# A change to a kernel

A Trainium2 kernel in Tile. Each change is traced through the code before it is run; then its result is given, and at the end why.

## The inputs

From the reference program:

~~~python
D_MODEL = 1024
BATCH = 1
SEQ = 1024
DEPTH = 1
N_SB_HEADS = 8
SB_HEAD_DIM = 64
SB_WIDTH = N_SB_HEADS * SB_HEAD_DIM
POOL_WINDOWS = (2, 4, 8, 16)
N_POOL_GROUPS = len(POOL_WINDOWS)
POOL_GROUP_DIM = 128
POOL_WIDTH = N_POOL_GROUPS * POOL_GROUP_DIM
MIX_WIDTH = SB_WIDTH + POOL_WIDTH
IN_PROJ_WIDTH = 3 * SB_WIDTH + POOL_WIDTH
Q_BLOCK = 128
N_EXPERT_GROUPS = 4
EXPERTS_PER_GROUP = 4
N_EXPERTS = N_EXPERT_GROUPS * EXPERTS_PER_GROUP
TOP_K_IN_GROUP = 2
EXPERT_HIDDEN = 512
DEEPNORM_ALPHA = (2.0 * DEPTH) ** 0.25
DEEPNORM_BETA = (8.0 * DEPTH) ** -0.25
LN_EPS = 1e-5
N_MOD = 6
kernel_name = "hybrid_stickbreak_pool_hmoe_deepnorm_adaln"
_drawn_inputs = setup_inputs
def setup_inputs(seed: int = 0) -> dict:
    key = jax.random.key(seed)
    ks = jax.random.split(key, 20)
    f32 = jnp.float32
    n = lambda k, shape, s: jax.random.normal(k, shape, f32) * s
    d = D_MODEL
    w_in = n(ks[4], (DEPTH, d, IN_PROJ_WIDTH), d ** -0.5)
    v_cols = jnp.zeros((IN_PROJ_WIDTH,), f32).at[2 * SB_WIDTH:3 * SB_WIDTH].set(1.0)
    w_in = w_in * (1.0 + (DEEPNORM_BETA - 1.0) * v_cols)
    return {
        "x": n(ks[0], (BATCH, SEQ, d), 1.0),
        "c": n(ks[1], (BATCH, d), 1.0),
        "w_ada": n(ks[2], (DEPTH, d, N_MOD * d), 0.1 * d ** -0.5),
        "b_ada": n(ks[3], (DEPTH, N_MOD * d), 0.01),
        "w_in": w_in,
        "w_pool": n(ks[5], (DEPTH, N_POOL_GROUPS, POOL_GROUP_DIM, POOL_GROUP_DIM), POOL_GROUP_DIM ** -0.5),
        "pool_scale": 1.0 + n(ks[6], (DEPTH, POOL_WIDTH), 0.05),
        "w_out": n(ks[7], (DEPTH, MIX_WIDTH, d), DEEPNORM_BETA * MIX_WIDTH ** -0.5),
        "ln1_g": 1.0 + n(ks[8], (DEPTH, d), 0.02),
        "ln1_b": n(ks[9], (DEPTH, d), 0.02),
        "w_router_group": n(ks[10], (DEPTH, d, N_EXPERT_GROUPS), d ** -0.5),
        "b_router_group": n(ks[11], (DEPTH, N_EXPERT_GROUPS), 0.01),
        "w_router_expert": n(ks[12], (DEPTH, d, N_EXPERTS), d ** -0.5),
        "b_router_expert": n(ks[13], (DEPTH, N_EXPERTS), 0.01),
        "w_gate": n(ks[14], (DEPTH, N_EXPERTS, d, EXPERT_HIDDEN), d ** -0.5),
        "w_up": n(ks[15], (DEPTH, N_EXPERTS, d, EXPERT_HIDDEN), DEEPNORM_BETA * d ** -0.5),
        "w_down": n(ks[16], (DEPTH, N_EXPERTS, EXPERT_HIDDEN, d), DEEPNORM_BETA * EXPERT_HIDDEN ** -0.5),
        "ln2_g": 1.0 + n(ks[17], (DEPTH, d), 0.02),
        "ln2_b": n(ks[18], (DEPTH, d), 0.02),
    }
def setup_inputs(seed=0):
    import zlib
    import numpy as np
    out = dict(_drawn_inputs(seed))
    spreads = {}
    factors = {'b_ada': 6.167,
     'pool_scale': 3.402,
     'ln1_g': 24.574,
     'ln1_b': 23.372,
     'b_router_group': 200.0,
     'b_router_expert': 200.0,
     'ln2_g': 23.757,
     'ln2_b': 23.998,
     'w_router_expert': 19.226,
     'w_router_group': 6.523,
     'w_gate': 5.814,
     'w_up': 5.431,
     'w_down': 5.434}
    for name, (base, spread) in spreads.items():
        noise = np.random.default_rng([zlib.crc32(name.encode()), seed]).standard_normal(out[name].shape)
        drawn = base * np.exp(spread * noise) if base else spread * noise
        out[name] = __import__('jax').numpy.asarray(drawn.astype(out[name].dtype))
    for name, factor in factors.items():
        out[name] = (out[name] * factor).astype(out[name].dtype)
    return out
~~~

## The kernel

This version passes the check below. Parts that the changes do not touch are left out, as marked.

~~~python
from contextlib import ExitStack
import numpy as np
import concourse.bass as bass
import concourse.tile as tile
from concourse import mybir
from concourse._compat import with_exitstack
F32 = mybir.dt.float32
F32R = mybir.dt.float32r
BF16 = mybir.dt.bfloat16
I32 = mybir.dt.int32
AF = mybir.ActivationFunctionType
OP = mybir.AluOpType
PSUM = bass.MemoryType.PSUM
DRAM = bass.MemoryType.DRAM
P = 128
S = 1024
D = 1024
NT = S // P
KC = D // P
HD = 64
HB = 64
QB = 32
QUARTER = tuple(slice(QB * q, QB * q + QB) for q in range(4))
PICK = (mybir.EngineType.Pool, lambda nc: nc.gpsimd)
HALF = (slice(0, HD), slice(HD, P))
TG = 2
NPAIR = 4
ALPHA = 2.0 ** 0.25
EPS = 1e-5
NE = 16
NCH = 24
GRP = 4
NG = NCH // GRP
NOTOK = 4096
NS = 2
ND = NE - NS
L2 = 1
L4 = 2
NB = 2
PY = 1
PT = 0.0
NFILL = 47
NSB = NFILL - 2
XN = "dppdpapp"
ADS = 1
XD = ()
SGD = 0
SGA = 1
WS = "vvvv"
PRE = 0
SPLIT = 800
NSP = 5
RB = 0
TB = 1
MT = 2
# ... lines 56 to 63 stand in the diff
ADA = (0, 2, 4, 6, 8, 11, 14, 17, 20)
AB = 6
WB = 3
XA0 = 4
WO = (4, 8)
WOP = (1, 3, 5, 7)
WL = (0, 0)
ULV = ()
# ... lines 72 to 79 stand in the diff
ORDERS = (UP, UP, DN, DN)
WINDOWS = (2, 4, 8, 16)
def row_bcast(ap, n, off=0):
    return bass.AP(tensor=ap.tensor, offset=ap.offset + off, ap=[[0, P], [1, n]])
@with_exitstack
def hybrid_layer(ctx: ExitStack, tc: tile.TileContext, x, c, w_ada, b_ada, w_qk, w_v, w_p, w_pool,
                 pool_scale, w_out, ln1_g, ln1_b, w_r, b_r, w_moe, ln2_g, ln2_b, eye, out):
    nc = tc.nc
    consts = ctx.enter_context(tc.tile_pool(name="consts", bufs=1))
    dram = ctx.enter_context(tc.tile_pool(name="dram", bufs=1, space=DRAM))
    pss = ExitStack()
    ps = pss.enter_context(tc.tile_pool(name="ps", bufs=2, space=PSUM))
    ybuf = dram.tile([S, D], F32, name="ybuf")
    u2d = dram.tile([S, D], F32, name="u2d")
    table = dram.tile([P * P, 2], F32, name="table")
    modrow = dram.tile([32, P], F32, name="modrow")
    nc.scalar.preload_act_table_set("sigmoid_and_others")
    diff = consts.tile([P, P], I32, name="diff")
    nc.gpsimd.iota(diff, pattern=[[1, P]], base=0, channel_multiplier=-1)
    ident = consts.tile([P, P], F32, name="ident")
    nc.sync.dma_start(ident, eye)
    tri = consts.tile([P, P], BF16, name="tri")
    nc.vector.tensor_scalar(tri, diff, 0.0, None, op0=OP.is_gt)
    maskb = consts.tile([P, P], BF16, name="maskb")
    nc.vector.tensor_scalar(maskb, tri, -1.0, 1.0e30, op0=OP.add, op1=OP.mult)
    identb = consts.tile([P, P], BF16, name="identb")
    nc.vector.tensor_scalar(identb, diff, 0.0, None, op0=OP.is_equal)
    zcol = consts.tile([P, 1], F32, name="zcol")
    nc.gpsimd.memset(zcol, 0.0)
    cnt_i = consts.tile([P, 16], I32, name="cnt_i")
# ... lines 110 to 113 left out
    sg = consts.tile([P, D], F32, name="sg")
    nhalf = consts.tile([P, 1], F32, name="nhalf")
    nc.gpsimd.memset(nhalf, -0.5)
    mod = consts.tile([P, 48], F32, name="mod")
# ... lines 118 to 121 left out
    def after(a, b, c=mybir.DependencyClass.NoSync):
        tc.add_manual_dep(b.ins, a.ins.name, mybir.DependencyInfo(c, mybir.DependencyReason.DATA), reason="order")
    def layer_norm_stats(src, st):
        bn = st.tile([P, 2, 6], F32, name="bn")
        for h in range(2):
            nc.vector.bn_stats(bn[:, h], src[:, h * 512:(h + 1) * 512])
        mv = st.tile([P, 2], F32, name="mv")
        nc.vector.bn_aggr(mv, bn.rearrange("p a b -> p (a b)"))
        rs = st.tile([P, 1], F32, name="rs")
        nc.vector.tensor_scalar(rs, mv[:, 1:2], EPS, None, op0=OP.add)
        nc.gpsimd.tensor_tensor(rs, rs, nhalf, op=OP.pow)
        return mv[:, 0:1], rs
    low, attn, ph = ExitStack(), ExitStack(), ExitStack()
    hold = ctx.enter_context(tc.tile_pool(name="hold", bufs=1))
    arena = hold.tile([P, 4, D], F32, name="arena")
    mixT = hold.tile([P, KC, S], F32, name="mixT")
    if True:
        up = ph.enter_context(tc.tile_pool(name="up", side="right", bufs=1))
        uh = up.tile([P, KC, S], F32R, name="uh")
        ul = up.tile([P, KC, S], F32R, name="ul")
        wi = ph.enter_context(tc.tile_pool(name="wi", side="right", bufs=2))
        sgl = [None]
        def load_w(src, raw=None, m="av"):
            raw_first = raw is not None
            if raw is None:
                raw = wi.tile([P, KC, P], F32, name="wraw", bufs=1)
            nc.sync.dma_start(raw, src)
            h = wi.tile([P, KC, P], F32R, name="wh")
            if m[0] == "a":
                ih = nc.scalar.activation(h, raw, AF.Copy)
                if raw_first and SGA:
                    after(sgl[0], ih)
            elif m[0] == "v":
                nc.vector.tensor_copy(h, raw)
            else:
                nc.gpsimd.tensor_copy(h, raw)
            l = wi.tile([P, KC, P], F32R, name="wl")
            (nc.vector if m[1] == "v" else nc.gpsimd).tensor_sub(l, raw, h)
            return h, l
        def evac_q(q):
            return lambda p, cs: nc.scalar.activation(q[:, cs], p, AF.Copy, scale=HD ** -0.5)
        def evac_k(k):
            return lambda p, cs: nc.scalar.activation(k[:, cs], p, AF.Copy)
        Q, K = {}, {}
        def new_q(cpair):
            qk = qk1 if cpair % 2 else qk0
            Q[cpair] = qk.tile([P, S], F32, name="q")
            return evac_q(Q[cpair])
        def new_k(cpair):
            qk = qk1 if cpair % 2 else qk0
            K[cpair] = qk.tile([P, S], F32, name="k")
            return evac_k(K[cpair])
        def ada(d, wt):
            nc.sync.dma_start(wt, w_ada[d])
            nc.vector.tensor_tensor_reduce(wt, wt, sg, 1.0, bada[:, d:d + 1], op0=OP.mult, op1=OP.add,
                                           accum_out=mod[:, d:d + 1])
        with ExitStack() as p1:
# ... lines 179 to 181 left out
            def v_mm(pv, i, k):
                ts = slice(i * P, (i + 1) * P)
# ... lines 184 to 186 left out
            def half_mm(k, n, zqk, pv):
                cs = slice(n * 512, (n + 1) * 512)
# ... lines 189 to 194 left out
            def modulate(k, n):
                cs = slice(n * 512, (n + 1) * 512)
                s1, h1 = mod[:, 8 + k:9 + k], mod[:, k:k + 1]
                nc.scalar.activation(uh[:, k, cs], xT[:, k, cs], AF.Identity, bias=h1, scale=s1)
                nc.vector.tensor_scalar(xT[:, k, cs], xT[:, k, cs], s1, h1, op0=OP.mult, op1=OP.add)
                (nc.vector if (k, n) in ULV else nc.gpsimd).tensor_sub(ul[:, k, cs], xT[:, k, cs], uh[:, k, cs])
            def accumulators():
                zqk, zv = ps.tile([P, 1024], F32, name="zz"), ps.tile([P, 1024], F32, name="zz")
                return zqk, [ps.tile([P, 512], F32, name="mm") for _ in range(2)] + [zv[:, :512], zv[:, 512:]]
            xT = mixT
            with ExitStack() as p0:
                adap = p0.enter_context(tc.tile_pool(name="adap", bufs=AB))
                st = p0.enter_context(tc.tile_pool(name="st", bufs=3))
                cc = st.tile([P, KC], F32, name="cc", bufs=1)
                nc.sync.dma_start(cc, c)
                sc = st.tile([P, KC], F32, name="sc", bufs=1)
                nc.scalar.activation(sc, cc, AF.Sigmoid)
                nc.vector.tensor_mul(sc, sc, cc)
                cb = adap.tile([P, KC, P], F32, name="wada")
                nc.vector.tensor_copy(cb, sc[:, :, None].to_broadcast([P, KC, P]))
# ... lines 215 to 219 left out
                else:
                    sgl[0] = nc.scalar.activation(sg, pz, AF.Copy)
                def x_tile(i):
                    xt = arena[:, i] if i < 4 else adap.tile([P, D], F32, name="wada")
                    nc.sync.dma_start(xt, x[i * P:(i + 1) * P])
                    mean, rs = layer_norm_stats(xt, st)
                    nb = st.tile([P, 1], F32, name="nb")
                    if XN[i] != "a":
                        nc.vector.tensor_scalar(nb, mean, -1.0, None, op0=OP.mult)
                        eng = nc.gpsimd if XN[i] == "p" else nc.vector
                        eng.tensor_scalar(xt, xt, nb, rs, op0=OP.add, op1=OP.mult)
                    else:
                        nc.vector.tensor_scalar(nb, mean, rs, -1.0, op0=OP.mult, op1=OP.mult)
                        nc.scalar.activation(xt, xt, AF.Identity, bias=nb, scale=rs)
                    for g in range(2):
                        pt = ps.tile([P, 4, P], F32, name="tr")
                        for j in range(4):
                            nc.tensor.transpose(pt[:, j], xt[:, (4 * g + j) * P:(4 * g + j + 1) * P], ident)
                        dst = xT[:, 4 * g:4 * g + 4, i * P:(i + 1) * P]
                        if (i, g) in XD:
                            nc.vector.tensor_copy(dst, pt)
                        else:
                            ev = nc.scalar.activation(dst, pt, AF.Copy)
                            if SGA:
                                after(sgl[0], ev)
# ... lines 245 to 255 left out
                for k in range(KC):
# ... lines 257 to 260 left out
                    ada(8 + k, arena[:, k % 4] if k >= 4 else adap.tile([P, D], F32, name="wada"))
                    ada(k, adap.tile([P, D], F32, name="wada"))
# ... lines 263 to 267 left out
                    nc.scalar.activation(wvh[:, k], wvr, AF.Copy)
                    nc.gpsimd.tensor_sub(wvl[:, k], wvr, wvh[:, k])
                    nc.vector.tensor_scalar(mod[:, 8 + k:9 + k], mod[:, 8 + k:9 + k], 1.0, None, op0=OP.add)
# ... lines 271 to 277 left out
            def evacuate(n, zqk, pv):
                cs = slice(n * 512, (n + 1) * 512)
                qe(zqk[:, :512], cs)
                ke(zqk[:, 512:], cs)
                for i in range(4):
                    nc.scalar.activation(V[:, :, 4 * n + i], pv[i].rearrange("p (c t) -> p c t", c=NPAIR), AF.Copy)
# ... lines 284 to 287 left out
            for k in range(KC):
                modulate(k, 1)
                half_mm(k, 1, zqk, pv)
                for d in range(16 + ADA[k], 16 + ADA[k + 1]):
                    ada(d, arena[:, d % 4])
# ... lines 293 to 296 left out
        NN = [attn.enter_context(tc.tile_pool(name="n0", bufs=1)).tile([P, 2, S], F32, name="N0")]
        pps = ExitStack()
        pp = pps.enter_context(tc.tile_pool(name="pp", bufs=1))
        NN.append(pp.tile([P, 2, S], F32, name="N1"))
        ST = {}
        behind_av = [None]
        def s1(cp, i):
            nk = S - i * P
            ts = slice(i * P, (i + 1) * P)
            cuts = (0, nk) if nk <= 512 else (0, nk // 2, nk)
            zs = []
            for c0, c1 in zip(cuts, cuts[1:]):
                z = ps.tile([P, 2, 512], F32, name="zz")[:, :, :c1 - c0]
                mid = max(P, (c1 - c0) // 2)
                for a, b in ((0, mid), (mid, c1 - c0)):
                    if a == b:
                        continue
                    for hd, r in enumerate(HALF):
                        mm = nc.tensor.matmul(z[:, hd, a:b], Q[cp][r, ts], K[cp][r, i * P + c0 + a:i * P + c0 + b],
                                              start=True, stop=c0 > 0 or a > 0)
                        if behind_av[0] is not None:
                            after(behind_av[0], mm)
# ... lines 319 to 322 left out
                zs.append((z, c0, c1))
            u = units.index((cp, i))
            ST[cp, i] = zs, arena[:, 2 * (u % 2):2 * (u % 2) + 2], NN[(u + 1) % 2 if u < 3 * NT else 0]
        def s1b(cp, i):
            nk = S - i * P
            zs, E, N = ST[cp, i]
            for z, c0, c1 in zs:
                n1 = min(c1, nk - 1)
                nc.scalar.activation(N[:, :, c0 + 1:n1 + 1], z[:, :, :n1 - c0], AF.Sigmoid, scale=-1.0)
                nc.scalar.activation(E[:, :, c0:c1], z, AF.Sigmoid)
        def s2(cp, i):
            nk = S - i * P
            zs, E, N = ST[cp, i]
            for hd in range(2):
                nc.vector.tensor_tensor_scan(N[:, hd, 1:nk], N[:, hd, 1:nk], zcol.to_broadcast([P, nk - 1]), 1.0,
                                             op0=OP.mult, op1=OP.add)
                nc.vector.tensor_mul(E[:, hd, 1:nk], E[:, hd, 1:nk], N[:, hd, 1:nk])
        def s4(cp, i):
            nb = NT - i
            E = ST.pop((cp, i))[1]
            ATs = [[], []]
            for hd in range(2):
                for g in range(0, nb, 4):
                    n = min(4, nb - g)
                    AT = ap.tile([P, 4, P], F32, name="AT", bufs=4)
                    ATs[hd].append(AT)
                    pt = ps.tile([P, 4, P], F32, name="tr")
                    for j in range(n):
                        nc.tensor.transpose(pt[:, j], E[:, hd, (g + j) * P:(g + j + 1) * P], ident)
# ... lines 352 to 453 left out
        for _ in fill:
# ... lines 455 to 458 left out
        pt = ps.tile([P, 512], F32, name="tr")
# ... lines 460 to 466 left out
    XG = [vrow[3], vrow[1], vrow[0]]
    G1R, SH2R, S2R, G2R = (row_bcast(modrow[:], D, r * D) for r in range(4))
    p3s = ExitStack()
    p3 = p3s.enter_context(tc.tile_pool(name="p3", side="right", bufs=1))
# ... lines 471 to 537 left out
        nc.vector.tensor_scalar(var, var, scale, EPS, op0=OP.mult, op1=OP.add)
        nc.gpsimd.tensor_tensor(var, var, nhalf, op=OP.pow)
    def square_sum(xt, nm):
        sq = p3.tile([P, 1], F32, name="sq", bufs=2)
        junk = p3.tile([P, D], BF16, name="junk")
        nc.scalar.activation(junk, xt, AF.Square, bias=nm, accum_out=sq)
        inv_std(sq, 1.0 / D)
        return sq
    def bn_sum(xt):
        bn = p3.tile([P, 2, 6], F32, name="bn")
        for h in range(2):
            nc.vector.bn_stats(bn[:, h], xt[:, h * 512:(h + 1) * 512])
        mv = p3.tile([P, 2], F32, name="mv", bufs=2)
# ... lines 551 to 554 left out
    def affine(xt, nm, rs, g, b, cut, order=lambda *a: None):
        v, p = slice(0, cut), slice(cut, D)
        order("d", nc.vector.scalar_tensor_tensor(xt[:, v], xt[:, v], nm, g[:, v], op0=OP.add, op1=OP.mult))
        nc.vector.scalar_tensor_tensor(xt[:, v], xt[:, v], rs, b[:, v], op0=OP.mult, op1=OP.add)
        order("p", nc.gpsimd.tensor_scalar(xt[:, p], xt[:, p], nm, rs, op0=OP.add, op1=OP.mult))
        nc.gpsimd.tensor_mul(xt[:, p], xt[:, p], g[:, p])
        nc.gpsimd.tensor_add(xt[:, p], xt[:, p], b[:, p])
# ... lines 562 to 571 left out
    def wout_mm(n):
# ... lines 573 to 582 left out
        for h in range(2):
# ... lines 584 to 592 left out
            nc.vector.scalar_tensor_tensor(xt[:, cs], xt[:, cs], ALPHA, pm, op0=OP.mult, op1=OP.add,
                                           accum_out=hs[:, h:h + 1])
            yield
        last = n == NT - 1
        if last:
            nm, rs = bn_sum(xt)
        else:
            nm = p3.tile([P, 1], F32, name="nm", bufs=2)
            nc.vector.tensor_scalar(nm, hs[:, 0:1], hs[:, 1:2], -1.0 / D, op0=OP.add, op1=OP.mult)
            rs = square_sum(xt, nm)
        affine(xt, nm, rs, g1, b1, SPLIT)
        sx = p3.tile([P, 1], F32, name="sx", bufs=2)
        nc.scalar.activation(AX, xt, AF.Copy, scale=ALPHA, accum_out=sx)
        nc.sync.dma_start(ybuf[ts], AX)
        if last:
            nm, rs = bn_sum(xt)
        else:
            nm = p3.tile([P, 1], F32, name="nm", bufs=2)
            nc.vector.tensor_scalar(nm, sx, -1.0 / (D * ALPHA), None, op0=OP.mult)
            rs = square_sum(xt, nm)
        affine(xt, nm, rs, sc2, h2, SPLIT)
        nc.sync.dma_start(u2d[ts], xt)
    turned = []
    def wout_tail(n):
# ... lines 617 to 619 left out
        for g in range(2):
            if n >= NT - 2:
                pt = ps.tile([P, KC, P], F32, name="zz")[:, :4]
            else:
                pt = ps.tile([P, 4, P], F32, name="tr")
            for j in range(4):
                nc.tensor.transpose(pt[:, j], xt[:, (4 * g + j) * P:(4 * g + j + 1) * P], ident)
            if g and n == NT - 1:
                nc.vector.tensor_copy(uT[:, 4 * g:4 * g + 4], pt)
            else:
                turned[:] = [nc.scalar.activation(uT[:, 4 * g:4 * g + 4], pt, AF.Copy)]
        pr = ps.tile([P, 512], F32, name="tr")
        for k in range(KC):
            q = slice(32 * (k % 4), 32 * (k % 4) + 32)
            nc.tensor.matmul(pr[q, :P], wr[:, k], uT[:, k], start=k < 4, stop=k >= KC - 4)
        nc.scalar.activation(rowsb, pr[:, :P], AF.Copy)
# ... lines 636 to 638 left out
        if n in batches:
            pending.append(route(*batches[n]))
            next(pending[-1])
    def route(j0, j1):
        n = j1 - j0
        last = n == 1
        js = slice(j0, j1)
        t = lambda name, *sh, dt=F32: p3.tile([P, n, *sh], dt, name=f"{name}{n}", tag=f"r_{name}")
        X = mybir.AxisListType.X
        def first_max(v, k, m, oh):
            full = [P, n, k, 4]
            nc.vector.tensor_reduce(m, v, axis=X, op=OP.max)
# ... lines 651 to 653 left out
            nc.vector.tensor_reduce(km, oh, axis=X, op=OP.max)
# ... lines 655 to 661 left out
        nc.vector.scalar_tensor_tensor(es, o1[:, :, 1:], -3.0e38, lg[:, :, 1:], op0=OP.mult, op1=OP.add)
        first_max(es, 4, m2, o2)
        for ch, o in enumerate((o1[:, :, 1:], o2)):
# ... lines 665 to 670 left out
        gx, gy, gs, ed = t("gx", 4), t("gy", 4), t("gs"), t("ed")
        nc.vector.tensor_sub(gx, lg[:, :, 0], m1[:, :, 0:1].to_broadcast([P, n, 4]))
        nc.scalar.activation(gy, gx, AF.Sigmoid, scale=-1.0)
# ... lines 674 to 676 left out
        nc.vector.tensor_reduce(gs, gx, axis=X, op=OP.add)
        nc.vector.reciprocal(gs, gs)
        nc.vector.tensor_sub(m2, m2, m1[:, :, 1:])
        nc.vector.tensor_mul(m2, m2, goh)
        nc.vector.tensor_reduce(ed, m2, axis=X, op=OP.add)
        w = pay[:, js, :, 1]
        for ch, sign in enumerate((-1.0, 1.0)):
            nc.scalar.activation(w[:, :, ch], ed, AF.Sigmoid, scale=sign)
        nc.vector.tensor_mul(w, w, gs[:, :, None].to_broadcast([P, n, 2]))
        if last:
            junk = p3.tile([P, D], BF16, name="junk").bitcast(F32)
            MP = junk[:, 3 * P:3 * P + 64].rearrange("p (c e k) -> p c e k", c=2, e=16)
            nc.vector.tensor_scalar(MP[..., 0], M[:, 0], tok[:, NT - j1:NT - j0], None, op0=OP.mult)
# ... lines 690 to 695 left out
        if last:
            yield place(pr, junk, MP, M[:, 0], j0)
            return
        R = p3.tile([P, D], BF16, name="junk").bitcast(F32)[:, :n * 16].rearrange("p (n e) -> p n e", e=16)
        v, vi, a = t("v", 2), t("vi", 2, dt=I32), t("a", 2, dt=I32)
        nc.vector.scalar_tensor_tensor(R, prv, 16.0, eidx[:, None, :].to_broadcast([P, n, 16]), op0=OP.mult, op1=OP.add)
        nc.vector.tensor_mul(M, M, R[:, :, None, :].to_broadcast([P, n, 2, 16]))
        nc.vector.tensor_reduce(v, M, axis=X, op=OP.add)
# ... lines 704 to 710 left out
        for j in range(j0, j1):
            for ch in range(2):
                st = nc.gpsimd.indirect_dma_start(
                    out=table[:], out_offset=bass.IndirectOffsetOnAxis(ap=slot[:, j, ch:ch + 1], axis=0),
                    in_=pay[:, j, ch], in_offset=None)
                for o in scatters:
                    tc.declare_no_dep(st.ins, o.ins, reason="slots are distinct")
                scatters.append(st)
# ... lines 719 to 722 left out
    def rank_experts(m):
# ... lines 724 to 726 left out
        g = p3.tile([P, D], BF16, name="junk").bitcast(F32)[0:1, :ND * ND].rearrange("p (a b) -> p a b", a=ND)
        full = [1, ND, ND]
        nc.vector.scalar_tensor_tensor(key, pc[0:1, NS:16], 16.0, eidx[0:1, NS:], op0=OP.mult, op1=OP.add)
        nc.vector.tensor_tensor(g, key[:, None, :].to_broadcast(full), key[:, :, None].to_broadcast(full), op=OP.is_gt)
        nc.vector.tensor_reduce(rank_of, g, axis=mybir.AxisListType.X, op=OP.add)
    def by_place(out, v, g):
# ... lines 733 to 736 left out
        with nc.allow_low_precision(reason="small integers"):
            nc.vector.tensor_reduce(out, g, axis=mybir.AxisListType.X, op=OP.add)
    placed = []
    def place(pr, junk, MP, M, i):
# ... lines 741 to 744 left out
        with nc.allow_low_precision(reason="ranks are small integers"):
            nc.vector.tensor_reduce(rank, M, axis=X, op=OP.add)
# ... lines 747 to 750 left out
        if not placed:
            placed.append(ps.tile([P, 512], F32, name="mm")[:, :2 * P].rearrange("p (s c) -> p s c", c=2))
        acc = placed[0]
        B = junk[:, P:3 * P].rearrange("p (b c) -> p b c", b=NT)
        hots = ((rowsb, t("hot", NT, 32)), (junk[:, :P], B))
        for ch, (A, B) in enumerate(hots):
# ... lines 757 to 765 left out
        return nc.vector.tensor_tensor(Ti[:, :, 0], acc[:, :, 0], Ti[:, :, 0], op=OP.add)
    NL, NH = 11, 3
    RAW = [arena[:, 2 * a:2 * a + 2].rearrange("p a (c n) -> p (a c) n", n=512) for a in range(2)]
    RAW += [mixT[:, 2 * a:2 * a + 2].rearrange("p a (c n) -> p (a c) n", n=512) for a in range(4)]
    def load_group(m):
        e, g = divmod(m, NG)
        gs = slice(g * GRP, (g + 1) * GRP)
        if e < NS:
            return nc.sync.dma_start(RAW[m % NL], w_moe[e, :, gs])
        r = nc.values_load(perm[0:1, e - NS:e - NS + 1], engines=[mybir.EngineType.SP], min_val=0, max_val=NE - 1)
        return nc.sync.dma_start(RAW[m % NL], w_moe[bass.ds(r, 1), :, gs].rearrange("o p c n -> (o p) c n"))
# ... lines 777 to 781 left out
    def advance_queue(n):
        while n > 0 and queue:
            if next(queue[0], queue) is queue:
# ... lines 785 to 787 left out
    def push(n):
        def gen():
            for i, _ in enumerate(wout_mm(n)):
                if i == RB and pending:
                    next(pending.pop(0))
# ... lines 793 to 798 left out
        queue.append(gen())
# ... lines 800 to 818 left out
    ring = moe.enter_context(tc.tile_pool(name="ring", bufs=1))
    RAW += [ring.tile([P, GRP, 512], F32, name=f"raw{i}") for i in range(len(RAW), NL)]
    LR = [ring.tile([P, GRP, 512], F32R, name=f"LR{i}") for i in range(NH)]
    HR = [ring.tile([P, GRP, 512], F32R, name=f"HR{i}") for i in range(NH)]
    XA = [[ring.tile([P, KC, P], F32R, name=f"xa{a}{i}") for i in range(2)] for a in range(2)]
    for m in range(6, NL):
        load_group(m)
    nc.gpsimd.memset(XG[0], 0.0)
    while pending:
        next(pending.pop(0))
    wout_tail(NT - 1)
    ready = next(pending.pop(0))
# ... lines 831 to 836 left out
    nc.vector.tensor_reduce(cntmax, pc[0:1, :16], axis=mybir.AxisListType.X, op=OP.max)
    nblk = consts.tile([1, 16], I32, name="nblk")
    nc.vector.tensor_scalar(nblk, cnt, P - 1, None, op0=OP.add)
# ... lines 840 to 842 left out
    ps = ctx.enter_context(tc.tile_pool(name="ps2", bufs=2, space=PSUM))
    act = moe.enter_context(tc.tile_pool(name="act", bufs=2))
    xb = act.tile([P, KC, HB], F32, name="xb", bufs=1)
    g2row = sg
    nc.sync.dma_start(g2row, G2R)
    gb = RAW[8].rearrange("p (r a) n -> p r (a n)", r=2)
    newest = {}
    def note(k, ins):
        newest[k] = ins
        return ins
    def split_group(s):
        m = NG * (s // NSP) + s % NSP
        r, l, h = RAW[m % NL], LR[s % NH], HR[s % NH]
        for a in range(2):
            cs = slice(2 * a, 2 * a + 2)
            rnd = note("a", nc.scalar.activation(h[:, cs], r[:, cs], AF.Copy))
            if s == 0:
                after(turned[0], rnd)
            sub = note("d", nc.vector.tensor_sub(l[:, cs], r[:, cs], h[:, cs]))
            if s < NH:
                after(ready, sub)
    TP = act.tile([P, 2, ND, 2], F32, name="TP", bufs=1)
    def slots(e, b, n):
        if e < NS:
            return Ti[:n, b * 16 + e, 0:1], T[:n, b * 16 + e, 1:2]
        return TP.bitcast(I32)[:n, b, e - NS, 0:1], TP[:n, b, e - NS, 1:2]
    def pick(e):
        r = nc.values_load(perm[0:1, e - NS:e - NS + 1], engines=[PICK[0]], min_val=0, max_val=NE - 1)
        src = Ti.rearrange("p (b e) c -> p b e c", e=16)[:, 0:2, bass.ds(r, 1)]
        PICK[1](nc).tensor_copy(TP.bitcast(I32)[:, :, e - NS:e - NS + 1], src)
    def gather(e, b, rows=P):
        return nc.gpsimd.indirect_dma_start(
            out=XG[2 if b else e % 2][:rows], out_offset=None, in_=u2d[:],
            in_offset=bass.IndirectOffsetOnAxis(ap=slots(e, b, rows)[0], axis=0),
# ... lines 877 to 887 stand in the diff
        for g in range(2):
            pt = ps.tile([P, 4, HB], F32, name="tr")
            for j in range(4):
                nc.tensor.transpose(pt[:, j], XG[2][:HB, (4 * g + j) * P:(4 * g + j + 1) * P], ident[:HB, :HB])
            note("a", nc.scalar.activation(xb[:, 4 * g:4 * g + 4], pt, AF.Copy))
    def behind(k, ins):
        if k in newest:
# ... lines 895 to 932 stand in the diff
            if i < NT:
                st.append(fin_stats(i, ys[i]))
                yield
            if i >= FL:
                fin_out(i - FL, ys[i - FL], *st[i - FL])
                yield
            if i < NT:
                st[i] = fin_rs(i, *st[i])
    sent = [[]]
# ... lines 942 to 948 stand in the diff
        if e + NS < NE:
            pick(e + NS)
        cnts = (P, HB)
        xa_h, xa_l = XA[e % 2]
        hts = []
        def raw(g, j):
            return RAW[(NG * e + g) % NL][:, j]
        def mm_split(o, xh, xl, s, j, first, end):
            tick()
            h, l = HR[s % NH][:, j], LR[s % NH][:, j]
            nc.tensor.matmul(o, xh, h, start=first, stop=False)
# ... lines 960 to 995 stand in the diff
                    split_ahead(s)
            return pg
        def tail_up(r):
            pg = ps.tile([P, 512], F32, name="mm", bufs=6)[:, :256]
            for k in range(KC):
                for q, qs in enumerate(QUARTER):
                    w = raw(2 * (q % 2) + k // GRP, k % GRP)[:, 256 * (q // 2):256 * (q // 2) + 256]
                    nc.tensor.matmul(pg[qs], xb[:, k, QUARTER[r]], w, start=k == 0, stop=k == KC - 1)
            s = act.tile([P, 256], F32, name="silut")
            note("a", nc.scalar.activation(s[HB:], pg[:HB], AF.Silu))
            note("d", nc.vector.tensor_mul(s[HB:], s[HB:], pg[HB:]))
            return s
        def tail_turn(s):
            pt = ps.tile([P, 2, P], F32, name="tr")
            for j in range(2):
                nc.tensor.transpose(pt[:, j, :HB], s[HB:, j * P:(j + 1) * P], ident[HB:, HB:])
            hh = act.tile([P, 2, P], F32, name="hh", bufs=4)[:, :, :HB]
            note("a", nc.scalar.activation(hh, pt[:, :, :HB], AF.Copy))
            return hh
        def tail_down(hh):
            py = ps.tile([P, 512], F32, name="mm", bufs=6)[:, :256]
            for k in range(4):
                h, j = divmod(k, 2)
                for q, qs in enumerate(QUARTER):
                    w = raw(4 + h, 2 * j + q // 2)[:, 256 * (q % 2):256 * (q % 2) + 256]
                    nc.tensor.matmul(py[qs], hh[:, j, QUARTER[h]], w, start=k == 0, stop=k == 3)
            return py
        def tail_out(r, py):
            rs, y = QUARTER[r], ytail
# ... lines 1025 to 1036 stand in the diff
            note("d", nc.vector.tensor_mul(s[:, :256], s[:, :256], pg[:, 256:]))
            return s
        def turn(s):
# ... lines 1040 to 1046 stand in the diff
            else:
                hh = act.tile([P, 2, P], F32, name="hh", bufs=4)
                note("a", nc.scalar.activation(hh, pt, AF.Copy))
            hts.append(hh)
        pys = []
        def down(g):
            for dh in range(2):
                if g == 0:
# ... lines 1055 to 1074 stand in the diff
            bn = act.tile([P, 4, 6], F32, name="bn4")
# ... lines 1076 to 1101 stand in the diff
        a1 = gated(pa1)
        t = {}
        with tc.If(n_e > P):
            prep_tail()
            t[0] = tail_up(0)
# ... lines 1107 to 1113 stand in the diff
        turn(a1)
        down(0)
# ... lines 1116 to 1125 stand in the diff
                tail_out(1, tail_down(tail_turn(t[1])))
        newest.clear()
        refill(range(NG * e + 4, NG * e + 6))
        send(1)
        sent.append(prev)
    def refill(ms):
        for m in ms:
            if m + NL < NE * NG:
                load_group(m + NL)
    g0 = gather(0, 0)
    for a in (1, 2):
        nc.gpsimd.memset(XG[a], 0.0)
    for s in range(NH):
        split_group(s)
    prep(0)
    ytail = act.tile([P, D], F32, name="ytail", bufs=1)
    nc.gpsimd.memset(ytail, 0.0)
    for e in range(NE):
        src = cnt[0:1, e:e + 1] if e < NS else cntp[0:1, e - NS:e - NS + 1]
        n_e = nc.values_load(src, min_val=0, max_val=S)
        if e == 0:
            scratch = act.tile([P, D], F32, name="y", bufs=1)[0:1, :2 * ND * ND].rearrange("p (r a b) -> p r a b", r=2, a=ND)
            for r, (o, v) in enumerate(((perm, eidx[0:1, NS:]), (cntp, cntf[:, NS:]))):
                calc = by_place(o, v, scratch[:, r])
                after(ready, next(calc))
                next(calc, None)
        expert(e, n_e)
    def overflow(e, b, done=None):
        idx = act.tile([P, 1], I32, name="oidx", bufs=1)
        gate = act.tile([P, 1], F32, name="ogate", bufs=1)
        col = bass.ds(b * 16 + e, 1)
# ... lines 1157 to 1160 left out
        xo = XG[0]
        nc.gpsimd.indirect_dma_start(out=xo, out_offset=None, in_=u2d[:],
                                     in_offset=bass.IndirectOffsetOnAxis(ap=idx[:, 0:1], axis=0),
                                     bounds_check=S - 1, oob_is_err=False)
        for g in range(NG):
            nc.sync.dma_start(RAW[g], w_moe[bass.ds(e, 1), :, g * GRP:(g + 1) * GRP].rearrange("o p c n -> (o p) c n"))
        xf = XG[2].rearrange("p (k t) -> p k t", t=P)
        for g in range(2):
            pt = ps.tile([P, 4, P], F32, name="tr")
            for j in range(4):
                nc.tensor.transpose(pt[:, j], xo[:, (4 * g + j) * P:(4 * g + j + 1) * P], ident)
            nc.scalar.activation(xf[:, 4 * g:4 * g + 4], pt, AF.Copy)
        hT = XG[1][:, :512].rearrange("p (f t) -> p f t", t=P)
        for half in range(2):
            pg = ps.tile([P, 512], F32, name="mm", bufs=6)
            for k in range(KC):
                nc.tensor.matmul(pg, xf[:, k], RAW[2 * half + k // GRP][:, k % GRP], start=k == 0, stop=k == KC - 1)
            sg_ = act.tile([P, 256], F32, name="silu")
            nc.scalar.activation(sg_, pg[:, :256], AF.Silu)
            nc.vector.tensor_mul(sg_, sg_, pg[:, 256:])
            pt = ps.tile([P, 2, P], F32, name="tr")
            for j in range(2):
                nc.tensor.transpose(pt[:, j], sg_[:, j * P:(j + 1) * P], ident)
            nc.scalar.activation(hT[:, 2 * half:2 * half + 2], pt, AF.Copy)
        y = act.tile([P, D], F32, name="y", bufs=1)
        for dh in range(2):
            cs = slice(dh * 512, (dh + 1) * 512)
            py = ps.tile([P, 512], F32, name="mm", bufs=6)
            for f in range(4):
                nc.tensor.matmul(py, hT[:, f], RAW[4 + f // 2][:, 2 * (f % 2) + dh], start=f == 0, stop=f == 3)
            nc.vector.scalar_tensor_tensor(y[:, cs], py, gate, g2row[:, cs], op0=OP.mult, op1=OP.mult)
        nc.gpsimd.indirect_dma_start(out=ybuf[:], out_offset=bass.IndirectOffsetOnAxis(ap=idx[:, 0:1], axis=0),
                                     in_=y, in_offset=None, bounds_check=S - 1, oob_is_err=False,
                                     compute_op=OP.add)
    top = nc.values_load(cntmax[0:1, 0:1], min_val=0, max_val=S)
    with tc.If(top > P + HB):
        with tc.For_i(0, NE, 1) as e:
            nb = nc.values_load(nblk[0:1, bass.ds(e, 1)], min_val=0, max_val=NT)
            with tc.For_i(2, nb, 1) as b:
                overflow(e, b)
            n_e = nc.values_load(cnt[0:1, bass.ds(e, 1)], min_val=0, max_val=S)
            with tc.If(n_e > P + HB):
                overflow(e, 1, slice(0, HB))
        newest.clear()
        e = nc.values_load(perm[0:1, ND - 1:ND], min_val=0, max_val=NE - 1)
        overflow(e, 0)
        overflow(e, 1, slice(HB, P))
        for i in range(NT):
            nc.sync.dma_start(YT[i], ybuf[i * P:(i + 1) * P])
        for _ in final(YT):
            pass
    moe.close()
def layouts(inp):
# ... lines 1214 to 1219 left out
    out["w_ada"] = f(w_ada.T.reshape(48, P, D))
# ... lines 1221 to 1227 left out
    out["w_out"] = f(np.asarray(inp["w_out"])[0].reshape(KC, P, D).transpose(1, 0, 2))
    for n in ("ln1_g", "ln1_b", "ln2_g", "ln2_b"):
        out[n] = f(inp[n])
    w_r = np.concatenate([np.asarray(inp["w_router_group"])[0], np.asarray(inp["w_router_expert"])[0]], axis=1)
# ... lines 1232 to 1234 left out
    wg, wu = (np.asarray(inp[n])[0].reshape(NE, KC, P, 2, 256) for n in ("w_gate", "w_up"))
    wd = np.asarray(inp["w_down"])[0].reshape(NE, 4, P, 2, 512)
    w_moe = np.empty((NE, P, NCH, 512), np.float32)
    gu = w_moe[:, :, :16].reshape(NE, P, 2, KC, 2, 256)
    gu[:, :, :, :, 0] = wg.transpose(0, 2, 3, 1, 4)
    gu[:, :, :, :, 1] = wu.transpose(0, 2, 3, 1, 4)
    w_moe[:, :, 16:] = wd.transpose(0, 2, 1, 3, 4).reshape(NE, P, 8, 512)
# ... lines 1242 to 1246 left out
def kernel(**inputs):
# ... lines 1248 to 1252 left out
    for name in _INS:
        a = lay[name]
        arrays[f"in_{name}_dram"] = a
        args.append(nc.dram_tensor(f"in_{name}_dram", a.shape, mybir.dt.from_np(a.dtype), kind="ExternalInput").ap())
    args.append(nc.dram_tensor("out_0_dram", (S, D), F32, kind="ExternalOutput").ap())
# ... lines 1258 to 1260 left out
    return np.ascontiguousarray(r.results[0]["out_0_dram"][::-1]).reshape(1, S, D)
~~~

## The check

Each version is built for the chip and then run in the instruction-level simulator with its race detector on. The run must end, and the outputs must be finite and agree with the reference within bounds. A version can fail by a data race, a semaphore race, a deadlock, NaN or inf, wrong values, a read of memory that it has not written, or a refusal by the build. The simulator fills memory that was never written with NaN and refuses most reads of bytes that still belong to an earlier tile. Tile gives a tile its slot at its first write; tiles of one tag take their slots in the order in which the code first writes them, while other ready work may be reordered; a deadlock over slots is found when the kernel is built.

## Change 1, to the kernel above

~~~diff
--- before.py
+++ after.py
@@ -56,8 +56,7 @@
 MP_ = 6
 TURNS = (0, 13, 1, 12, 2, 11, 3, 10, 4, 9, 5, 8, 6, 7)
 LS = 800
-BS1 = 14
-BR1 = 2
+BS1 = 2
 BS2 = 16
 BR2 = 2
 BATCH = ((1, 0), (3, 2), (5, 4), (6, 6), (7, 7))
@@ -72,8 +71,6 @@
 XL = ((), (), (4,), (5,), (6,), (), (7,), ())
 ADA2 = 2
 FILL = (3, "q1", "k1", 2, "q2", "k2", 1, "q3", 0, "k3")
-FS = 720
-FACT = (1, 3, 4, 5, 6, 7)
 FL = 2
 UP = tuple(range(8))
 DN = tuple(range(7, -1, -1))
@@ -877,11 +874,16 @@
             bounds_check=S - 1, oob_is_err=False)
     def prep(e):
         h, l = XA[e % 2]
+        if e == NE - 1:
+            xlast.append(ring.tile([P, KC, P], F32, name="xlast", tag="xa10"))
         for g in range(2):
             pt = ps.tile([P, 4, P], F32, name="tr")
             for j in range(4):
                 nc.tensor.transpose(pt[:, j], XG[e % 2][:, (4 * g + j) * P:(4 * g + j + 1) * P], ident)
             gs = slice(4 * g, 4 * g + 4)
+            if e == NE - 1:
+                note("a", nc.scalar.activation(xlast[0][:, gs], pt, AF.Copy))
+                continue
             note("a", nc.scalar.activation(h[:, gs], pt, AF.Copy))
             note("d", nc.vector.tensor_sub(l[:, gs], pt, h[:, gs]))
     def prep_tail():
@@ -895,38 +897,24 @@
             after(newest[k], ins)
     stores = []
     def fin_stats(i, y):
-        if i in FACT:
-            nm, var = mod[:, i:i + 1], mod[:, 8 + i:9 + i]
-            junk = act.tile([P, D], F32, name="y", bufs=1)
-            behind("a", nc.scalar.activation(junk, y, AF.Copy, scale=-1.0 / D, accum_out=nm))
-            behind("a", nc.scalar.activation(junk, y, AF.Square, bias=nm, accum_out=var))
-            return nm, var
-        bn = act.tile([P, 2, 6], F32, name="bn")
-        for h in range(2):
-            behind("d", nc.vector.bn_stats(bn[:, h], y[:, h * 512:(h + 1) * 512]))
-        mv = mod[:, 32 + 2 * i:34 + 2 * i]
-        nc.vector.bn_aggr(mv, bn.rearrange("p a b -> p (a b)"))
-        return mv[:, 0:1], mv[:, 1:2]
+        nm, var = mod[:, i:i + 1], mod[:, 8 + i:9 + i]
+        junk = XA[NE % 2][0].rearrange("p k t -> p (k t)")
+        behind("a", nc.scalar.activation(junk, y, AF.Copy, scale=-1.0 / D, accum_out=nm))
+        behind("a", nc.scalar.activation(junk, y, AF.Square, bias=nm, accum_out=var))
+        return nm, var
     def fin_rs(i, nm, var):
-        rs, nb = mod[:, 16 + i:17 + i], mod[:, 24 + i:25 + i]
-        if i in FACT:
-            nc.gpsimd.tensor_scalar(rs, var, 1.0 / D, EPS, op0=OP.mult, op1=OP.add)
-        else:
-            nc.gpsimd.tensor_scalar(rs, var, EPS, None, op0=OP.add)
-            nc.gpsimd.tensor_scalar(nm, nm, -1.0, None, op0=OP.mult)
+        rs = mod[:, 16 + i:17 + i]
+        nc.gpsimd.tensor_scalar(rs, var, 1.0 / D, EPS, op0=OP.mult, op1=OP.add)
         nc.gpsimd.tensor_tensor(rs, rs, nhalf, op=OP.pow)
-        nc.gpsimd.tensor_tensor(nb, nm, rs, op=OP.mult)
-        return nm, rs, nb
-    def fin_out(i, y, nm, rs, nb):
-        v, p = slice(0, FS), slice(FS, D)
-        behind("d", nc.vector.scalar_tensor_tensor(y[:, v], y[:, v], nm, gb[:, 0, v], op0=OP.add, op1=OP.mult))
-        nc.vector.scalar_tensor_tensor(y[:, v], y[:, v], rs, gb[:, 1, v], op0=OP.mult, op1=OP.add)
-        behind("a", nc.scalar.activation(y[:, p], y[:, p], AF.Identity, bias=nb, scale=rs))
-        nc.gpsimd.tensor_mul(y[:, p], y[:, p], gb[:, 0, p])
-        nc.gpsimd.tensor_add(y[:, p], y[:, p], gb[:, 1, p])
+        return nm, rs
+    def fin_out(i, y, nm, rs):
+        behind("d", nc.vector.scalar_tensor_tensor(y, y, nm, gb[:, 0], op0=OP.add, op1=OP.mult))
+        nc.vector.scalar_tensor_tensor(y, y, rs, gb[:, 1], op0=OP.mult, op1=OP.add)
         stores.append(nc.sync.dma_start(out[i * P:(i + 1) * P], y))
-    YT = [RAW[9 + a].rearrange("p (r a) n -> p r (a n)", r=2)[:, r] for a in range(2) for r in range(2)]
-    YT += [arena[:, r] for r in range(4)]
+    def row_tiles(t):
+        return [t.rearrange("p (r a) n -> p r (a n)", r=2)[:, r] for r in range(2)]
+    YT = [y for t in (RAW[9], RAW[10]) for y in row_tiles(t)]
+    xlast, ntail, bulk, outs = [], [], [], []
     def final(ys):
         st = []
         for i in range(NT + FL):
@@ -942,7 +930,7 @@
     def expert(e, n_e):
         newest.clear()
         stores.clear()
-        last = e == NE - 1
+        last, late = e == NE - 1, e >= NE - 2
         gather(e, 1, HB)
         if not last:
             gather(e + 1, 0)
@@ -960,36 +948,45 @@
             nc.tensor.matmul(o, xh, l, start=False, stop=False)
             nc.tensor.matmul(o, xl, h, start=False, stop=end)
         def split_ahead(s):
-            if s + NH < NE * NSP:
+            if s + NH < (NE - 1) * NSP:
                 split_group(s + NH)
         def whole_of_ybuf(ins):
             for o in sent[-1]:
                 after(o, ins, mybir.DependencyClass.Sync)
-        def rest(t):
+        def rest():
+            if not late:
+                return
             if not last:
-                return
-            if t == 0:
                 nc.sync.dma_start(gb[:, 0], row_bcast(ln2_g, D))
                 nc.sync.dma_start(gb[:, 1], row_bcast(ln2_b, D))
+                for i in range(2):
+                    YT.extend(row_tiles(ring.tile([P, GRP, 512], F32, name=f"yt{i}", tag=f"HR{i}")))
+                ntail.extend(row_tiles(ring.tile([P, GRP, 512], F32, name="ntail", tag="LR0")))
+                nc.gpsimd.memset(ntail[0][:HB], 0.0)
                 for i in range(NT):
                     whole_of_ybuf(nc.sync.dma_start(YT[i], ybuf[i * P:(i + 1) * P]))
-            if t == 1:
-                for b in range(2):
-                    whole_of_ybuf(nc.gpsimd.indirect_dma_start(
-                        out=XG[2 if b else e % 2][:cnts[b]], out_offset=None, in_=ybuf[:],
-                        in_offset=bass.IndirectOffsetOnAxis(ap=slots(e, b, cnts[b])[0], axis=0),
-                        bounds_check=S - 1, oob_is_err=False))
-        bulk, ticks = iter(final(YT)), [0]
+                bulk.append(iter(final(YT)))
+            for b in range(2):
+                whole_of_ybuf(nc.gpsimd.indirect_dma_start(
+                    out=XG[2 if b else e % 2][:cnts[b]], out_offset=None, in_=ybuf[:],
+                    in_offset=bass.IndirectOffsetOnAxis(ap=slots(e, b, cnts[b])[0], axis=0),
+                    bounds_check=S - 1, oob_is_err=False))
+        ticks = [0]
         def tick():
             ticks[0] += 1
             n = ticks[0] - BS1
-            if last and n >= 0 and n % BR1 == 0:
-                next(bulk, None)
+            if last and n >= 0 and n % 3 != 2:
+                next(bulk[0], None)
         def gate_up(half, mid=None):
             pg = ps.tile([P, 512], F32, name="mm", bufs=6)
             for k in range(KC):
                 s = NSP * e + 2 * half + k // GRP
-                mm_split(pg, xa_h[:, k], xa_l[:, k], s, k % GRP, k == 0, k == KC - 1)
+                if last:
+                    tick()
+                    nc.tensor.matmul(pg, xlast[0][:, k], raw(2 * half + k // GRP, k % GRP),
+                                     start=k == 0, stop=k == KC - 1)
+                else:
+                    mm_split(pg, xa_h[:, k], xa_l[:, k], s, k % GRP, k == 0, k == KC - 1)
                 if mid and k in mid:
                     mid[k]()
                 if k % GRP == GRP - 1:
@@ -1025,12 +1022,12 @@
             for q, qs in enumerate(QUARTER):
                 nc.scalar.activation(y[rs, 256 * q:256 * q + 256], py[qs], AF.Copy, scale=slots(e, 1, HB)[1][rs])
             nc.vector.tensor_mul(y[rs], y[rs], g2row[rs])
-            if last:
+            if late:
                 nc.vector.tensor_add(y[rs], y[rs], XG[2][rs])
                 bn = act.tile([P, 4, 6], F32, name="bn4")[rs]
                 for h in range(2):
                     nc.vector.bn_stats(bn[:, h], y[rs, h * 512:(h + 1) * 512])
-                norm_rows(y, rs, bn[:, :2])
+                norm_rows(y if last else ntail[0], y, rs, bn[:, :2])
         def gated(pg):
             s = act.tile([P, 512], F32, name="silu")
             note("a", nc.scalar.activation(s[:, :256], pg[:, :256], AF.Silu))
@@ -1040,7 +1037,7 @@
             pt = ps.tile([P, 2, P], F32, name="tr")
             for j in range(2):
                 nc.tensor.transpose(pt[:, j], s[:, j * P:(j + 1) * P], ident)
-            if not hts:
+            if not hts and not last:
                 hh = act.tile([P, 2, 2, P], F32R, name="hs")
                 note("a", nc.scalar.activation(hh[:, 0], pt, AF.Copy))
                 note("d", nc.vector.tensor_sub(hh[:, 1], pt, hh[:, 0]))
@@ -1055,20 +1052,26 @@
                     pys.append(ps.tile([P, 512], F32, name="mm", bufs=6))
                 for f in range(2):
                     k, w = 2 * g + f, raw(4 + g, 2 * f + dh)
-                    if g < NSP - 4:
+                    if g < NSP - 4 and not last:
                         mm_split(pys[dh], hts[g][:, 0, f], hts[g][:, 1, f], NSP * e + 4 + g, 2 * f + dh, k == 0, k == 3)
                     else:
                         tick()
                         nc.tensor.matmul(pys[dh], hts[g][:, f], w, start=k == 0, stop=k == 3)
         prev = []
         ys_ = {}
-        def norm_rows(y, rs, bn):
+        def norm_rows(o, y, rs, bn):
             mv = act.tile([P, 2], F32, name="mv")[rs]
             nc.vector.bn_aggr(mv, bn.rearrange("p a b -> p (a b)"))
             nc.vector.tensor_scalar(mv[:, 0:1], mv[:, 0:1], -1.0, None, op0=OP.mult)
             nc.vector.tensor_scalar(mv[:, 1:2], mv[:, 1:2], EPS, None, op0=OP.add)
             nc.gpsimd.tensor_tensor(mv[:, 1:2], mv[:, 1:2], nhalf[rs], op=OP.pow)
-            affine(y[rs], mv[:, 0:1], mv[:, 1:2], gb[rs, 0], gb[rs, 1], LS)
+            v, p = slice(0, LS), slice(LS, D)
+            nm, inv, g, b = mv[:, 0:1], mv[:, 1:2], gb[rs, 0], gb[rs, 1]
+            nc.vector.scalar_tensor_tensor(o[rs, v], y[rs, v], nm, g[:, v], op0=OP.add, op1=OP.mult)
+            nc.vector.scalar_tensor_tensor(o[rs, v], o[rs, v], inv, b[:, v], op0=OP.mult, op1=OP.add)
+            nc.gpsimd.tensor_scalar(o[rs, p], y[rs, p], nm, inv, op0=OP.add, op1=OP.mult)
+            nc.gpsimd.tensor_mul(o[rs, p], o[rs, p], g[:, p])
+            nc.gpsimd.tensor_add(o[rs, p], o[rs, p], b[:, p])
         def emit():
             y = ys_[0] = act.tile([P, D], F32, name="y", bufs=1)
             gate = slots(e, 0, P)[1]
@@ -1076,26 +1079,29 @@
             for dh, py in enumerate(pys):
                 ys = slice(dh * 512, dh * 512 + 512)
                 nc.vector.scalar_tensor_tensor(y[:, ys], py, gate, g2row[:, ys], op0=OP.mult, op1=OP.mult)
-                if last:
+                if late:
                     nc.vector.tensor_add(y[:, ys], y[:, ys], XG[e % 2][:, ys])
                     for q in range(ys.start, ys.stop, 256):
                         nc.vector.bn_stats(bn[:, q // 256], y[:, q:q + 256])
+            if not last:
+                send(0)
+            if late:
+                norm_rows(y if last else XG[e % 2], y, slice(0, P), bn)
             if last:
-                norm_rows(y, slice(0, P), bn)
+                send(0)
         def send(b):
             n = cnts[b]
             sc = nc.gpsimd.indirect_dma_start(
                 out=out if last else ybuf[:], out_offset=bass.IndirectOffsetOnAxis(ap=slots(e, b, n)[0], axis=0),
                 in_=ys_[b][:n], in_offset=None, bounds_check=S - 1, oob_is_err=False,
-                **({} if last else dict(compute_op=OP.add)))
-            for o in stores if last else ():
+                **({} if late else dict(compute_op=OP.add)))
+            for o in stores + outs if last else ():
                 after(o, sc, mybir.DependencyClass.Sync)
             for o in sent[-1]:
                 after(o, sc, mybir.DependencyClass.Sync)
             for o in prev:
                 tc.declare_no_dep(sc.ins, o.ins, reason="tokens of one expert are distinct")
             prev.append(sc)
-        rest(0)
         pa0 = gate_up(0)
         a0 = gated(pa0)
         pa1 = gate_up(1, {MT: lambda: turn(a0)})
@@ -1107,7 +1113,7 @@
             with tc.If(n_e > P + QB):
                 t[1] = tail_up(1)
         newest.clear()
-        rest(1)
+        rest()
         refill(range(NG * e, NG * e + 4))
         if not last:
             prep(e + 1)
@@ -1116,10 +1122,19 @@
         split_ahead(NSP * e + 4)
         down(1)
         ys_[1] = ytail
-        for _ in bulk if last else ():
-            pass
+        if last:
+            for _ in bulk[0]:
+                pass
+            for b, o_rows in enumerate((XG[(e - 1) % 2], ntail[0])):
+                sc = nc.gpsimd.indirect_dma_start(
+                    out=out, out_offset=bass.IndirectOffsetOnAxis(ap=slots(e - 1, b, cnts[b])[0], axis=0),
+                    in_=o_rows[:cnts[b]], in_offset=None, bounds_check=S - 1, oob_is_err=False)
+                for o in stores:
+                    after(o, sc, mybir.DependencyClass.Sync)
+                for o in outs:
+                    tc.declare_no_dep(sc.ins, o.ins, reason="tokens of one expert are distinct")
+                outs.append(sc)
         emit()
-        send(0)
         with tc.If(n_e > P):
             tail_out(0, tail_down(tail_turn(t[0])))
             with tc.If(n_e > P + QB):
~~~

### Trace

1. Hunks in order.
- Constants: `BS1` 14→2; `BR1`, `FS`, `FACT` removed.
- `prep`: expert 15 writes a new F32 tile `xlast` in `ring`, tag "xa10".
- `fin_stats`, `fin_rs`, `fin_out`: ScalarE statistics into `junk = XA[0][0]` (F32R), VectorE output; `YT` starts with four row tiles.
- `late = e >= 14`.
- `split_ahead` bound `(NE - 1) * NSP`; `rest()` at e=14 loads `gb` and `YT`, with new tiles on tags "HR0", "HR1", "LR0"; `ybuf` gathers at e=14 and 15; `tick` pattern; plain matmuls for e=15.
- `tail_out`: normalises when `late`, into `ntail[0]` at e=14.
- `turn`, `down`: no split at e=15.
- `norm_rows`: separate output.
- `emit`, `send`: `send(0)` moves into `emit`; no accumulate when `late`.
- Expert end: two new scatters into `out`.

2. Does `gb` overwrite live weights? `gb` is `RAW[8]`, slot `m % 11`. Groups with slot 8: 74, 85, and 96 (not loaded, `m + NL < NE * NG`). Expert 14 owns groups 84 to 89, so 85 is its g=1. It is read by split s=71 (m = 84+1) and by `tail_up` through `raw(2*(q%2) + k//GRP, ...)`. Both are traced before `rest()`. `tail_down` reads `raw(4+h)`, groups 88 and 89, slots 0 and 1. Group 85 is loaded at `refill(range(76-4, 76))` of e=12, earlier. `gb` is free at that point.

3. Do the first four `YT` tiles overwrite weights? `RAW[9]` holds group 86 and `RAW[10]` group 87, expert 14's g=2 and g=3, read by splits s=72, 73 and `tail_up`, all ahead of `rest()`. The next groups there would be 97 and 98, never loaded. Expert 15 owns 90 to 95, slots 2 to 7: `RAW[2..5]` in `mixT`, `RAW[6]`, `RAW[7]`. Group 95 arrives from `refill` of m=84 after `rest()` at e=14, before `down(1)` of e=15. `arena` (slots 0, 1) is no longer used for `YT`, so groups 88 and 89 survive.

4. Tags "HR0", "HR1", "LR0", `bufs=1`: is the old tile touched after the new one is written? The last split is s=74 (74 < 75), issued by `split_ahead(71)` in `gate_up(0)` of e=14. Slots: 70→1, 71→2, 72→0, 73→1, 74→2. `HR[0]`, `LR[0]` (s=72) and `HR[1]` (s=73) are last read in `gate_up(1)`, before `rest()`. `down(0)` reads s = 70+4 = 74, slot 2, which is not reused. Later calls: `split_ahead(74)` gives 77, and e=15 gives 78 and up, all refused by the bound. Sizes match, [P,4,512] at 4 bytes. The old tiles release before the new first writes, so no slot cycle forms.

5. Tag "xa10": `XA[1][0]` is last read by `mm_split` of e=13. `prep(15)` runs at e=14, binds `h, l` but reaches `continue` before any access; expert 15 binds `xa_h` and takes the `xlast[0][:, k]` branch. Both halves g=0,1 of `xlast` are written before e=15 reads them. The matmul operands `xlast` and `raw` are both F32, as in `overflow`'s form; `hh` from `turn` is F32 [P,2,P], indexed `hts[g][:, f]`.

6. `junk = XA[16 % 2][0]` is read by `gate_up` of e=14 and written only from ticks of e=15 onward. It is the same tile, so the write follows the reads. ScalarE writing F32R by Copy occurs in `prep`; the Trainium skill does not say whether Square with an accumulator output differs for F32R. If the accumulator sums fp32 results, as the Trainium skill's "ScalarE activation tables" describes, `nm` and `var` are unaffected by the rounding of `junk`. This remains a small build risk.

7. Does `final` run out or misindex? `YT` has 4 + 2·2 = 8 entries after `rest()` at e=14. Yields: 8 + 8 = 16. Ticks at e=15: 8+8 in `gate_up`, 4+4 in `down` = 24; n runs 0 to 22, minus the seven values 2,5,…,20, leaving 16 calls. The generator is drained by `for _ in bulk[0]`, so all 8 `stores` exist before the scatters. `stores.clear()` runs at the start of e=15, before tick 1. `fin_rs` returns two values and `fin_out` takes two. `mod` columns i, 8+i, 16+i stay below 24.

8. Values by token class. `YT` is loaded at e=14 behind `sent[-1]`, expert 13's scatters, which chain back through `for o in sent[-1]`. Tokens untouched by 14 and 15 get the bulk result. At e=14 `XG[0]` gathers `ybuf` rows, `y` adds them, `send(0)` writes full rows without accumulate, and `norm_rows` puts the result in `XG[0]`. At e=15 the gather waits on expert 14's sends, so a token in both experts reads the updated row. Order into `out`: `stores`, then `outs`, then expert 15's scatters through `stores + outs`. Last writer is the complete one in each class.

9. Does `XG[0]` last until its scatter? `prep(14)` read it at e=13; expert 15 has no `gather(e + 1, 0)`, its `rest()` writes `XG[1]` and `XG[2]`. `XG[1]` is read by `prep(15)` at e=14 first. `XG[0]` is intact, and rows with out-of-bounds indices are skipped by `bounds_check`.

10. `ntail[0][:HB]` is memset before the conditional writes, so the scatter reads written bytes when the `If` is skipped. `ytail` at e=14 now holds full sums; rows 0:32 or 32:64 not rewritten belong to slots at or beyond the count, whose indices presumably hold `NOTOK` 4096; the table fill is left out. Expert 15's `send(1)` reads `ytail` after its own `tail_out`.

11. Race on `ybuf`: the `YT` loads at e=14 read all of `ybuf`, and `send(0)` of e=14 writes rows afterwards. The manual edges name only `sent[-1]`. But `ybuf` is a `dram.tile`, and the kernel needs `declare_no_dep` to free its scatters from each other, which shows that accesses to it are tracked. The read precedes the write in trace order, so the scatter gets its wait. The same holds for the gather at e=14 against `send(0)`, also linked through `XG[0]` and `y`.

12. `y` (`bufs=1`) at e=14: `send(0)` reads it, `norm_rows` reads it and writes `XG[0]`; no write follows the send. In the tail, `y[rs]`, `gb[rs]`, `o[rs]` share start partitions 0 or 32. GpSimd touches SBUF only. `out` races: `outs` pairs are distinct slots of one expert; all other pairs carry Sync edges.

13. Overflow branch: `ybuf` holds experts 0 to 14 as full rows; `overflow(e, 0)` and `overflow(e, 1, ...)` add the last expert, unchanged. It reloads `RAW[0..5]` only, leaving `gb` in slot 8. `YT[4..7]` are live ring tiles and `final` rewrites all rows.

14. Weighing. No printed line gives a certain fault. The riskiest new access is expert 14's overwriting scatter into `ybuf` after the `YT` loads, closed by the tracking on `ybuf = dram.tile(...)`; the tag reuse is closed by `s + NH < (NE - 1) * NSP`. Residual risks are the F32R `junk` and F32 tiles on F32R tags at build. The forecast is a pass.

Verdict before the run: it passes the check (chance of passing: 72 in 100).

### Result

The version passed the check. It also gave the right result on a Trainium2 chip.

## Why change 1 passed

A near version read memory that it had not written, or went out of bounds:

~~~text
RuntimeError: Attempt to read data for sbuf tensor ntail_9779 (id: 555) accessed memory that's potentially conflicting with
  - LR0_4272 (line 818, id: 383)
~~~

From that version to this one:

~~~diff
--- before.py
+++ after.py
@@ -963,4 +963,5 @@
                     YT.extend(row_tiles(ring.tile([P, GRP, 512], F32, name=f"yt{i}", tag=f"HR{i}")))
                 ntail.extend(row_tiles(ring.tile([P, GRP, 512], F32, name="ntail", tag="LR0")))
+                nc.gpsimd.memset(ntail[0][:HB], 0.0)
                 for i in range(NT):
                     whole_of_ybuf(nc.sync.dma_start(YT[i], ybuf[i * P:(i + 1) * P]))
~~~

The version holds because `ntail[0]` is written under its own name before a read that always runs. `ntail` takes the slot of tag "LR0", so its bytes belong to `LR0` until written. Its only computed writes come from `norm_rows(y if last else ntail[0], ...)` in `tail_out`: rows 0:32 under `tc.If(n_e > P)`, rows 32:64 under `tc.If(n_e > P + QB)`. The scatter at expert 15 reads `o_rows[:cnts[b]]`, all `HB` = 64 rows, outside any `If`. `nc.gpsimd.memset(ntail[0][:HB], 0.0)` covers those 64 rows, after the last read of `LR[0]` (split 72, in `gate_up(1)` of expert 14).

The near version lacks only that line. Its message names `ntail_9779` against `LR0_4272`. The reader is not named; likely it is this scatter, with expert 14 at or below 160 tokens. The deciding rule is the check's: most reads of bytes that still belong to an earlier tile are refused, as this one was. The earlier kernel guards `ytail` likewise with `nc.gpsimd.memset(ytail, 0.0)`.

No chip run of the near version is shown. Unwritten rows would be dropped by `bounds_check=S - 1` if their indices are out of range, and the table fill is left out. The change itself was right on a chip.

The trace in hindsight. The forecast was right. Step 10 decided it, with step 4 freeing the "LR0" slot. Step 14 ranked the `ybuf` scatter as riskiest, while the near run shows the `ntail` read was the tight place. Step 12 says too much with "all other pairs carry Sync edges": the eight `stores` have no such edges among themselves and write separate rows, and expert 15's two scatters are freed from each other by `declare_no_dep` over `prev`. Step 10's "presumably hold `NOTOK`" rested on the left-out table fill. Step 11 inferred tracking of `ybuf` from `declare_no_dep`; the run with the race detector found no race there. The build accepted the F32R `junk` with Square and the F32 tiles on F32R tags, which settles the doubts of steps 6 and 14.

To carry over. When a change adds a tile on a reused tag, writes it only inside `tc.If` blocks and reads it with a DMA outside them, check that a write under the new name covers every row the DMA reads, even rows a bounds check would drop.
